# A change to a kernel

A Trainium2 kernel in raw Bass. Each change is traced through the code before it is run; then its result is given, and at the end why.

## The inputs

From the reference program:

~~~python
D_MODEL = 1024
BATCH = 1
SEQ = 256
DEPTH = 2
PLE_DIM = 256
MLA_HEADS = 8
MLA_NOPE = 64
MLA_ROPE = 32
MLA_V = 64
MLA_QK = MLA_NOPE + MLA_ROPE
MLA_Q_LORA = 384
MLA_KV_LORA = 128
ROPE_THETA = 10000.0
Q_BLOCK = 128
FNET_GROUPS = 4
GQA_Q_HEADS = 8
GQA_KV_HEADS = 2
GQA_GROUP = GQA_Q_HEADS // GQA_KV_HEADS
GQA_HEAD_DIM = 64
WINDOW = 128
WIN_BLOCK = 128
FFN_DIM = -(-8 * D_MODEL // (3 * 256)) * 256
RMS_EPS = 1e-6
IN_SPLITS = (MLA_Q_LORA, MLA_KV_LORA, MLA_ROPE,
             GQA_Q_HEADS * GQA_HEAD_DIM, GQA_KV_HEADS * GQA_HEAD_DIM, GQA_KV_HEADS * GQA_HEAD_DIM,
             D_MODEL, D_MODEL, D_MODEL)
IN_COLS = sum(IN_SPLITS)
N_HEADS = 16
HEAD_DIM = 64
ATTN_DIM = N_HEADS * HEAD_DIM
ROT_DIM = HEAD_DIM // 4
ROPE_THETA_2 = 500000.0
D_FF = 2816
FFN_RESIDUAL_WEIGHT = 0.5
N_A_LAYERS = DEPTH // 2
N_B_LAYERS = DEPTH - N_A_LAYERS
DILATION_PAIRS = ((128, 1), (512, 4), (2048, 16))
MOBA_BLOCK = 256
MOBA_TOPK = 3
MOBA_Q_CHUNK = 32
def setup_inputs(seed=0):
    out = dict(first_inputs(seed))
    for name, value in second_inputs(seed + 1).items():
        if name != "x":
            out[name + "_2"] = value
    return out
def setup_inputs(seed=0):
    import zlib
    import numpy as np
    out = dict(_drawn_inputs(seed))
    spreads = {}
    factors = {'mla_q_norm': 3.635,
     'gqa_sink': 5.743,
     'ffn1_norm_2': 8.0,
     'mix_norm_2': 8.0,
     'ffn2_norm_2': 8.0,
     'kv_norm_2': 8.0,
     'final_norm_2': 2.727}
    for name, (base, spread) in spreads.items():
        noise = np.random.default_rng([zlib.crc32(name.encode()), seed]).standard_normal(out[name].shape)
        drawn = base * np.exp(spread * noise) if base else spread * noise
        out[name] = __import__('jax').numpy.asarray(drawn.astype(out[name].dtype))
    for name, factor in factors.items():
        out[name] = (out[name] * factor).astype(out[name].dtype)
    return out
~~~

## The kernel

This version passes the check below. Parts that the changes do not touch are left out, as marked.

~~~python
import math
from contextlib import ExitStack
import numpy as np
import concourse.bass as bass
from concourse import mybir
P = 128
S = 256
T = S // P
D = 1024
DT = D // P
DEPTH = 2
PLE = 256
EPS = 1e-6
H1 = 8
NOPE, ROPE, VD = 64, 32, 64
# ... lines 16 to 29 left out
NCH = FFN // CH
# ... lines 31 to 46 left out
U_OUT, U_PROJ, U_FFN, U_PGATE, UNITS1 = 30, 34, 35, 68, 72
# ... lines 48 to 53 left out
HF_Z, HF_UQ, HF_UKV, HF_F, HF_GB, HF_BB, HF_GA, HF_BA, HF_GC, HF_BC, HF_OUT, HF_PROJ, HF_DOWN, HF_PG = (
# ... lines 55 to 58 left out
TN_MIX, TN_C, TN_QC, TN_KC, TN_Q, TN_K, TN_HEAD, TN_P, TN_MERGE, TN_FFN, TN_HID, TN_PLE = (
# ... lines 60 to 69 left out
CLASSES = {
    "half": (HALF1, HALF2),
# ... lines 72 to 78 left out
AHEAD_ONE, AHEAD_TWO = 6, 3
BASE = 1
BY_DMA = ("landed", "gain_in", "aux_in")
PER_LAYER = dict(
    landed=32 * UNITS1 // SLOTS, hi=UNITS1, lo=UNITS1,
    half_done=len(HALF1), turn_done=len(TURN1), score_done=2 * H1, gu_done=2 * NCH, pair_done=H1,
    half_hi=3 * FGROUPS, turn_hi=TURN_HI1.count("1"), pair_hi=H1,
    squared=14, inverse=14, gain_in=48, aux_in=32, silu=2 * NCH,
    h_ready=6, c_ready=2, x_ready=6, e_ready=2, merged=2,
# ... lines 88 to 90 left out
for _c, (_one, _) in CLASSES.items():
# ... lines 92 to 95 left out
def unit_ends():
# ... lines 97 to 104 left out
    def ffn(gu, hf):
        out = [*plain(1), ("gu_done", gu + 2)]
        for c in range(1, NCH):
            out += [*plain(1), ("gu_done", gu + 2 * c + 2), *plain(1)]
        return [*out, ("half_done", hf + 2)]
# ... lines 110 to 116 left out
    for units, hf in ((4, HF_GA), (2, HF_BA), (4, HF_GC), (2, HF_BC),
                      (4, HF_OUT), (1, HF_PROJ)):
        one += wide(units, hf)
    one += ffn(0, HF_DOWN) + wide(4, HF_PG)
# ... lines 121 to 124 left out
    two = ffn(0, 0) + wide(4, 2) + wide(4, 4) + values(6) + wide(4, 10)
    two += ffn(2 * NCH, 12) + wide(4, 14) + ffn(4 * NCH, 16)
    two += wide(4, 18) + values(20) + wide(4, 24) + ffn(6 * NCH, 26)
# ... lines 128 to 130 left out
    def __init__(self, before=None, amid=None, rest=None, seam=False):
        self.before = before or (lambda t, kt: None)
# ... lines 133 to 136 left out
class Place:
# ... lines 138 to 140 left out
    def at(self, name, n):
        key = {"landed": "landed", "gain_in": "gain_in"}.get(name.rstrip("0123456789"), name)
        per = PER_LAYER[key]
        if self.layer is None:
            v = DEPTH * per + n
        elif n >= 0:
            v = self.layer * per + n
        else:
            assert DEPTH == 2
            v = self.layer * (per + n)
        if self.chunk is not None:
            v = v + self.chunk * PER_CHUNK[key]
        return v if key in BY_DMA else v + BASE
    def read(self, cls, k):
        one, two = CLASSES[cls]
        if self.layer is None and k >= 0:
            return two[k], f"{cls}_read_{two[k]}", two[: k + 1].count(two[k])
        if k >= 0:
            return one[k], f"{cls}_read_{one[k]}", one[: k + 1].count(one[k])
        e = one[len(one) + k]
        return e, f"{cls}_read_{e}", one[: len(one) + k + 1].count(e) - one.count(e)
# ... lines 162 to 168 left out
def two_blocks(nc, A, out):
    ctx = ExitStack()
    with ctx:
# ... lines 172 to 179 left out
        xs = sb("xs", [P, T, D])
        h = sb("h", [P, T * D])
        act_hi = sb("act_hi", [P, DT, S], F32R)
        act_lo = sb("act_lo", [P, DT, S], F32R)
        gains = sb("gains", [P, 2, D])
# ... lines 185 to 193 left out
        stat = sb("stat", [P, 16, 2])
# ... lines 195 to 241 left out
        ps = ctx.enter_context(nc.psum_tensor("ps", [P, 8, 512], F32))
        hq = h[:, 0:T * H1 * QK].rearrange("p (t h c) -> p t h c", t=T, h=H1)
        ht = h[:, :].rearrange("p (t n) -> p t n", t=T)
# ... lines 245 to 250 left out
        def sem(name):
            if name not in sems:
                sems[name] = ctx.enter_context(nc.semaphore(name))
            return sems[name]
# ... lines 255 to 272 left out
        def _(sp):
# ... lines 274 to 317 left out
            sp.dma_start(xs[:, 0, :], A["x"][0, 0:P, :]).then_inc(s_in["x0"], 16)
            with sp.Fori(0, DEPTH) as li:
# ... lines 320 to 349 left out
                ffn_units(U_FFN, ("w_ffn_gate", "w_ffn_up", "w_ffn_down"), li)
                for j in range(4):
                    wide(U_PGATE + j, "w_ple_gate", li, 2 * j)
# ... lines 353 to 390 left out
            for t in range(T):
                sp.wait_ge(sem("result"), t + 1)
                sp.dma_start(out[0, t * P:(t + 1) * P, :], ht[:, t, :]).then_inc(s_in["out"], 16)
            sp.wait_ge(s_in["out"], 16 * T)
        @blk.tensor
        def _(pe):
            w = Place()
            def free_before(cls, k):
                _, name, n = w.read(cls, k - 2)
                pe.wait_ge(sem(name), w.at(name, n))
            def was_read(cls, k):
                _, name, n = w.read(cls, k)
# ... lines 403 to 438 left out
            def turn(k, src, n, rows=P, dst=None):
                free_before("turn", k)
                bank = ps[:, 2 + k % 2, :]
                for j in range(n):
                    last = nc.tensor.transpose(bank[0:rows, j * P:(j + 1) * P], src(j), ident[:, :])
                last.then_inc(sem("turn_done"), 1)
            def stay_warm(n):
                for _ in range(n):
                    nc.tensor.transpose(ps[:, 0, 0:P], ident[:, :], ident[:, :])
            def rows(k, name, n, src=None, ahead=AHEAD_TWO, first_turned=False):
                src = ht if src is None else src
                turned = [first_turned, False]
                def turn_tile(t):
                    if not turned[t]:
                        turned[t] = True
                        pe.wait_ge(sem(name), w.at(name, n + t + 1))
                        for g in range(2):
                            turn(k + 2 * t + g, lambda j: src[:, t, (4 * g + j) * P:(4 * g + j + 1) * P], 4)
                def before(t, kt):
                    if kt == 0:
                        turn_tile(t)
                    if kt % 4 == 0:
                        turn_hi_there(k + 2 * t + kt // 4)
                def amid(t, kt):
                    if kt == ahead:
                        turn_tile(1)
                def rest(t, kt):
                    if kt % 4 == 0:
                        was_read("turn", k + 2 * t + kt // 4)
                return Ready(before, amid, rest, True), turn_tile
            def wide_job(u, units, hf, hi, lo, ready=None, late=None):
                for j0 in range(0, units, 2):
                    for t in range(T):
                        for j in range(j0, min(j0 + 2, units)):
                            if j == 0:
                                free_before("half", hf + t)
                            if late and (j, t) == (units - 1, T - 1):
                                late()
                            vh, vl = u_view(whi, u + j, 2, D), u_view(wlo, u + j, 2, D)
                            outs = [ps[:, 4 + 2 * t + n, :] for n in range(2)]
                            last = unit_product(u + j, t, 2 * j,
                                                [(outs, hi[:, 2 * j + k, t * P:(t + 1) * P], lo[:, 2 * j + k, t * P:(t + 1) * P],
                                                  [vh[:, k, n * 512:(n + 1) * 512] for n in range(2)],
                                                  [vl[:, k, n * 512:(n + 1) * 512] for n in range(2)]) for k in range(2)],
                                                j == 0, j == units - 1, ready)
                            if j == units - 1:
                                last.then_inc(sem("half_done"), 1)
                            elif t == T - 1:
                                last.then_inc(sem("used"), 1)
            def ffn(u, gu, tn, hf, ready, between=None):
                def gate_up(u, gu, ready=None):
                    def tile(t, units=range(2)):
                        if 0 in units:
                            free_before("gu", gu + t)
                        for j in units:
                            vh, vl = u_view(whi, u + j, 4, 512), u_view(wlo, u + j, 4, 512)
                            last = unit_product(u + j, t, 4 * j,
                                                [([ps[:, t, :]], act_hi[:, 4 * j + k, t * P:(t + 1) * P],
                                                  act_lo[:, 4 * j + k, t * P:(t + 1) * P], [vh[:, k, :]], [vl[:, k, :]])
# ... lines 498 to 507 left out
                def down(u, tn, tiles=range(T), start=False, stop=False, between=None):
# ... lines 509 to 511 left out
                    for t in tiles:
                        if start:
                            free_before("half", hf + t)
                            if w.layer is not None:
                                was_read("half", hf - 1)
# ... lines 517 to 523 left out
                            last.then_inc(sem("half_done"), 1)
# ... lines 525 to 552 left out
            def head(i, sc, tn, q, k, v, causal):
                rows = q[0].shape[0]
# ... lines 555 to 596 left out
            def attend(heads, values, others):
                n = len(heads)
                for s in range(n):
                    if 1 <= s < n - 1:
                        heads[s + 1][0]()
                    if s == 2:
                        was_read("half", values + T - 1)
                    if s == 2 + n // 2:
                        was_read("half", values + 2 * T - 1)
# ... lines 606 to 626 left out
            def layer1():
                ready = rows(TN_MIX, "h_ready", 0, ahead=AHEAD_ONE, first_turned=True)[0]
                for c in range(3):
                    cols = Z_CUTS[c + 1] - Z_CUTS[c]
                    for t in range(T):
# ... lines 632 to 635 left out
                        free_before("half", HF_Z + 2 * c + t)
                        for j in range(2):
                            u = U_Z + 2 * c + j
                            vh, vl = u_view(whi, u, 4, cols), u_view(wlo, u, 4, cols)
                            last = unit_product(u, t, 4 * j,
                                                [([ps[:, 4 + 2 * t, 0:cols]], act_hi[:, 4 * j + k, t * P:(t + 1) * P],
                                                  act_lo[:, 4 * j + k, t * P:(t + 1) * P], [vh[:, k, :]], [vl[:, k, :]])
# ... lines 643 to 645 left out
                        last.then_inc(sem("half_done"), 1)
                cols = H1 * QK // 2
                for j in range(2):
# ... lines 649 to 651 left out
                    for t in range(T):
                        free_before("half", HF_UQ + 2 * j + t)
# ... lines 654 to 658 left out
                        last.then_inc(sem("half_done"), 1)
                was_read("half", HF_Z + 5)
# ... lines 661 to 667 left out
                for t in range(T):
                    free_before("half", HF_UKV + t)
# ... lines 670 to 673 left out
                    last.then_inc(sem("half_done"), 1)
                dh, dl = u_view(whi, U_DFT, 2, 3 * S), u_view(wlo, U_DFT, 2, 3 * S)
                def over_width(g):
                    for t in range(T):
                        hf = HF_F + 3 * g + t
                        free_before("half", hf)
                        last = product([([ps[:, 4 + 2 * (hf % 2), :]], act_hi[:, 2 * g + k, t * P:(t + 1) * P],
                                         act_lo[:, 2 * g + k, t * P:(t + 1) * P],
                                         [dh[:, k, 0:2 * S]], [dl[:, k, 0:2 * S]]) for k in range(2)], True, True)
                        last.then_inc(sem("half_done"), 1)
                def over_tokens(g):
                    hf = HF_F + 3 * g + 2
                    free_before("half", hf)
                    for t in range(T):
                        was_read("half", HF_F + 3 * g + t)
# ... lines 689 to 697 left out
                    last.then_inc(sem("half_done"), 1)
# ... lines 699 to 705 left out
                was_read("half", HF_UKV + 1)
# ... lines 707 to 721 left out
                def half_job(i, hi, lo, tiles=range(T)):
# ... lines 723 to 725 left out
                    for t in tiles:
                        hf = HF_GB + 2 * c + t
                        if j == 0:
                            free_before("half", hf)
# ... lines 730 to 733 left out
                            last.then_inc(sem("half_done"), 1)
# ... lines 735 to 739 left out
                others += [lambda i=i: half_job(i, act_hi, act_lo) for i in range(4)]
                branch = [lambda i=i: half_job(i, four_hi, four_lo) for i in range(4, 7)]
                branch += [lambda t=t: half_job(7, four_hi, four_lo, (t,)) for t in range(T)]
                def first_branch():
                    was_read("half", HF_F + 3 * FGROUPS - 1)
                    branch[0]()
                others += [first_branch, *branch[1:]]
                attend_beside(heads, others)
                def last_head(t, kt):
                    if (t, kt) == (0, 1):
                        heads[-1][2]()
                def pairs_read(t, kt):
                    if kt == 0:
                        was_read("pair", H1 - T + t)
                wide_job(U_GATE_A, 4, HF_GA, act_hi, act_lo, Ready(pairs_read, last_head))
                wide_job(U_BR_A, 2, HF_BA, co_hi, co_lo)
                wide_job(U_GATE_C, 4, HF_GC, act_hi, act_lo)
                pe.wait_ge(sem("aux_in"), w.at("aux_in", 32))
                for t in range(T):
                    turn(TN_P + t, lambda j: probT[:, 0, t, j * P:(j + 1) * P], PLE // P)
                merged, turn_merged = rows(TN_MERGE, "h_ready", 2)
                wide_job(U_BR_C, 2, HF_BC, oc_hi, oc_lo, late=lambda: turn_merged(0))
                wide_job(U_OUT, 4, HF_OUT, act_hi, act_lo, merged)
                for t in range(T):
                    was_read("turn", TN_P + t)
                ready, turn_first = rows(TN_FFN, "h_ready", 4, ahead=AHEAD_ONE)
                unit_there(U_PROJ)
                vh, vl = u_view(whi, U_PROJ, 2, D), u_view(wlo, U_PROJ, 2, D)
                for t in range(T):
                    if t == 1:
                        was_read("half", HF_OUT)
                    last = product([([ps[:, 4 * t + n, :] for n in range(2)],
                                     hid_hi[:, k, t * P:(t + 1) * P], hid_lo[:, k, t * P:(t + 1) * P],
                                     [vh[:, k, n * 512:(n + 1) * 512] for n in range(2)],
                                     [vl[:, k, n * 512:(n + 1) * 512] for n in range(2)]) for k in range(2)],
# ... lines 775 to 782 stand in the diff
            for s in counted:
                pe.sem_inc(s, BASE)
            pe.wait_ge(s_ident, 2)
            w.layer = 0
            rows(TN_MIX, "h_ready", 0)[1](0)
            stay_warm(WARM_START)
            with pe.Fori(0, DEPTH) as li:
                w.layer = li
                layer1()
            w.layer = None
            u, gu, tn, hf, hr = 0, 0, 0, 0, 0
            def h_rows(ahead=AHEAD_TWO):
                nonlocal tn, hr
                hr += 2
                tn += 4
                return rows(tn - 4, "h_ready", hr - 2, ahead=ahead, first_turned=tn == 4)
            def ffn_here(ready):
                nonlocal u, gu, tn, hf
                u0, gu0, tn0, hf0 = u, gu, tn, hf
                u, gu, tn, hf = u + UNITS_FFN, gu + 2 * NCH, tn + 2 * NCH, hf + 2
                if tn == len(TURN2):
                    ffn(u0, gu0, tn0, hf0, ready)
                    return None
                after, turn_after = h_rows()
                ffn(u0, gu0, tn0, hf0, ready, lambda: turn_after(0))
                return after
            def wide_here(hi, lo, ready=None, late=None):
                nonlocal u, hf
                wide_job(u, 4, hf, hi, lo, ready, late)
                u, hf = u + 4, hf + 2
            def head_turner(name, n, src):
# ... lines 814 to 838 left out
            def value_block(c, j, t, hi, lo, steps=None):
                unit, half = u + 2 * c + j, hf + 2 * c + t
                if t == 0:
                    unit_there(unit)
                if j == 0:
                    free_before("half", half)
# ... lines 845 to 852 left out
                    last.then_inc(sem("half_done"), 1)
                elif t == T - 1:
                    last.then_inc(sem("used"), 1)
            def output_block(p, pair, tiles=range(T)):
# ... lines 857 to 862 left out
                for t in tiles:
                    if p == 0:
                        free_before("half", hf + t)
# ... lines 866 to 870 left out
                        last.then_inc(sem("half_done"), 1)
# ... lines 872 to 903 left out
            wide_here(act_hi, act_lo, ready)
            turn_q, last_q = head_turner("q_ready", 1, q2)
            wide_here(act_hi, act_lo, beside({(0, 4 + e): lambda e=e: turn_q(e) for e in range(4)}))
# ... lines 907 to 917 left out
            ready = mix(heads, 0, act_hi, act_lo, beside_values(turn_k))
# ... lines 919 to 923 left out
            wide_here(act_hi, act_lo, beside({(1, 4 + e): lambda e=e: turn_k(e) for e in range(4)}, ready))
# ... lines 925 to 928 left out
        def stat_of(w, n):
            return n % PER_LAYER["squared"] if w.layer is not None else n
        def scale_of(w, n):
            c = stat_of(w, n)
            return stat[:, c, 1:2]
# ... lines 934 to 936 left out
        def _(act):
            w = Place()
            done = [0]
            def split(n):
                for _ in range(n):
                    u = done[0]
                    if w.layer is None and u == len(ENDS2):
                        return
                    act.wait_ge(landed[u % SLOTS], w.at(f"landed{u % SLOTS}", 32 * (u // SLOTS + 1)))
                    if not at_start:
                        name, k = w.end_of(u - SLOTS)
                        act.wait_ge(sem(name), w.at(name, k))
                    words = unit_words(u) if w.layer is not None else UW
                    nc.scalar.activation(whi[:, u % SLOTS, 0:words], raw[:, u % SLOTS, 0:words], ACT.Copy)\
                        .then_inc(sem("hi"), 1)
                    done[0] += 1
# ... lines 953 to 956 left out
            def turned_copy(k, dst, n=4, rows=P):
                act.wait_ge(sem("turn_done"), w.at("turn_done", k + 1))
                nc.scalar.activation(dst, ps[0:rows, 2 + k % 2, 0:n * P].rearrange("p (j c) -> p j c", j=n),
                                     ACT.Copy).then_inc(sem("turn_read_a"), 1)
            def turned_rows_hi(k, tiles=range(T), dst=act_hi):
# ... lines 962 to 964 left out
            def half_there(hf):
                act.wait_ge(sem("half_done"), w.at("half_done", hf + 1))
            def half_bank(hf, banks=1):
                return ps[:, 4 + 2 * (hf % 2):4 + 2 * (hf % 2) + banks, :].rearrange("p b n -> p (b n)")
            def square(n, src):
                words = src.shape[-1]
                act.wait_ge(sem("squared"), w.at("squared", n))
                nc.scalar.activation(junk[:, 0:words], src, ACT.Square, scale=float(words) ** -0.5,
                                     accum_out=stat[:, stat_of(w, n), 0:1])\
                    .then_inc(sem("squared"), 1)
            def inverse_there(n):
                act.wait_ge(sem("inverse"), w.at("inverse", n + 1))
            def ffn(gu, tn, norm):
                def silu(gu, t, tn=None):
                    act.wait_ge(sem("gu_done"), w.at("gu_done", gu + t + 1))
                    if tn is not None:
                        act.wait_ge(sem("turn_done"), w.at("turn_done", tn + t + 1))
                    nc.scalar.activation(hid[:, t, :], ps[:, t, 0:CH], ACT.Silu, scale=scale_of(w, norm + t))\
                        .then_inc(sem("silu"), 1)
                def hidden_hi(tn, tiles=range(T), dst=hid_hi):
                    for t in tiles:
                        turned_hi(tn + t, dst[:, :, t * P:(t + 1) * P], CH // P)
                def chunk(gu, tn):
                    silu(gu, 0, tn)
                    hidden_hi(tn)
                    split(1)
                    silu(gu, 1, tn)
                    split(2)
                inverse_there(norm)
                silu(gu, 0)
                split(1)
                inverse_there(norm + 1)
                silu(gu, 1)
                split(1)
                chunk(gu + 2, tn)
                with act.Fori(0, NCH - 3) as i:
                    w.chunk = i
                    chunk(gu + 4, tn + 2)
                w.chunk = None
                done[0] += 3 * (NCH - 4)
                last = NCH - 1
                gu, tn = gu + 2 * last, tn + 2 * last
                hidden_hi(tn - T)
                silu(gu, 0, tn - T)
                split(1)
                hidden_hi(tn, (0,), tail[:, 0])
                silu(gu, 1, tn - T)
                split(1)
                hidden_hi(tn, (1,), tail[:, 0])
            def exps(i, scale=None, sink_h=None, causal=False):
                _, nm, sm, _, es = soft_of(i)
                if causal:
                    _, name, k = w.read("score", i)
# ... lines 1018 to 1042 left out
            def layer1():
                split(1)
                for t in range(T):
                    act.wait_ge(sem("half_read_v"), w.at("half_read_v", HF_Z + t + 1))
# ... lines 1047 to 1056 left out
                for j in range(2):
                    for t in range(T):
                        half_there(HF_UQ + 2 * j + t)
                        nc.scalar.activation(h[:, t * 2 * cols + j * cols:t * 2 * cols + (j + 1) * cols],
                                             half_bank(HF_UQ + 2 * j + t)[:, 0:cols], ACT.Copy)\
# ... lines 1062 to 1066 left out
                for t in range(T):
                    half_there(HF_UKV + t)
                    kv = half_bank(HF_UKV + t, 2).rearrange("p (h c) -> p h c", h=H1)
# ... lines 1070 to 1072 left out
                def width_hi(g):
                    for t in range(T):
                        hf = HF_F + 3 * g + t
                        half_there(hf)
                        nc.scalar.activation(fa_hi[:, t, :], half_bank(hf), ACT.Identity, scale=scale_of(w, t))\
                            .then_inc(sem("half_hi"), 1)
                def tokens_hi(g):
                    hf = HF_F + 3 * g + 2
                    half_there(hf)
                    nc.scalar.activation(four_hi[:, 2 * g:2 * g + 2, :],
                                         half_bank(hf).rearrange("p (j c) -> p j c", j=2), ACT.Copy)\
# ... lines 1084 to 1094 left out
                def other(x):
# ... lines 1096 to 1104 left out
                    if x in (1, 3):
                        for t in range(T):
                            half_there(HF_GB + x - 1 + t)
                            n0 = x // 2 * (D // 2)
                            nc.scalar.activation(gate[:, t, n0:n0 + D // 2], half_bank(HF_GB + x - 1 + t),
# ... lines 1110 to 1124 left out
                for gate_hf, before in ((HF_GA, ("half_read_v", 6 + 12 + 4)), (HF_GC, ("merged", 2))):
                    split(2)
                    for t in range(T):
                        half_there(gate_hf + t)
                        act.wait_ge(sem(before[0]), w.at(before[0], before[1] - 1 + t))
                        nc.scalar.activation(gate[:, t, :], half_bank(gate_hf + t, 2), ACT.Sigmoid, scale=scale_of(w, t))\
# ... lines 1131 to 1141 left out
                def copy_proj(t):
                    half_there(HF_PROJ + t)
                    src = ps[:, 4 * t:4 * t + 2, :].rearrange("p b n -> p (b n)")
                    nc.scalar.activation(gate[:, t, :], src, ACT.Copy).then_inc(sem("half_read_a"), 1)
                def square_half(n, hf):
                    half_there(hf)
                    square(n, half_bank(hf, 2))
                def square_x(n, t, ready):
                    act.wait_ge(sem("x_ready"), w.at("x_ready", ready))
                    square(n, xs[:, t, :])
# ... lines 1152 to 1162 left out
                ffn(0, TN_HID, 8)
                square_half(10, HF_DOWN)
                split(1)
                turned_rows_hi(TN_PLE, (0,))
                square_half(11, HF_DOWN + 1)
                split(1)
                turned_rows_hi(TN_PLE, (1,))
                split(2)
                def gate_e(t):
                    half_there(HF_PG + t)
                    nc.scalar.activation(ht[:, t, :], half_bank(HF_PG + t, 2), ACT.Sigmoid)\
                        .then_inc(sem("half_read_a"), 1)
                def square_e(n, t):
                    act.wait_ge(sem("e_ready"), w.at("e_ready", t + 1))
                    square(n, ht[:, t, :])
# ... lines 1178 to 1187 left out
            act.dma_start(gains[:, 0, :], A["gains"][0:1, :].partition_broadcast(P).rearrange("p a n -> p (a n)"))\
                .then_inc(s_in["gain"], 16)
            act.dma_start(xs[:, 1, :], A["x"][0, P:S, :]).then_inc(s_in["x1"], 16)
# ... lines 1191 to 1199 left out
            square(0, xs[:, 0, :])
# ... lines 1201 to 1203 left out
            square(1, xs[:, 1, :])
# ... lines 1205 to 1215 left out
            def square_tile(ready, t):
                act.wait_ge(sem("half_read_v"), w.at("half_read_v", ready + t + 1))
                square(sq + t, xs[:, t, :])
            def next_rows(again=False, dst=act_hi):
# ... lines 1220 to 1231 left out
            def ffn_here():
                nonlocal tn, hf, gu, hv
                ffn(gu, tn, sq - T)
                tn, hf, gu, hv = tn + 2 * NCH, hf + T, gu + 2 * NCH, hv + T
            def copy_out(dst, norm, early=None, between=None):
# ... lines 1237 to 1241 left out
                for t in range(T):
                    half_there(hf + t)
                    inverse_there(norm + t)
                    nc.scalar.activation(dst[:, t, :], half_bank(hf + t, 2), ACT.Identity, scale=scale_of(w, norm + t))\
# ... lines 1246 to 1251 left out
            def copy_values(c, t, norm):
                half_there(hf + 2 * c + t)
                nc.scalar.activation(v2[:, t, c * 512:(c + 1) * 512], half_bank(hf + 2 * c + t), ACT.Identity,
# ... lines 1255 to 1311 left out
        def _(dve):
# ... lines 1313 to 1319 left out
            def split(n):
                for _ in range(n):
                    u = done[0]
                    if w.layer is None and u == len(ENDS2):
                        return
                    dve.wait_ge(sem("hi"), w.at("hi", u + 1))
                    words = unit_words(u) if w.layer is not None else UW
                    nc.vector.tensor_tensor(wlo[:, u % SLOTS, 0:words], raw[:, u % SLOTS, 0:words],
                                            whi[:, u % SLOTS, 0:words].bitcast(F32), ALU.subtract)\
                        .then_inc(sem("lo"), 1)
                    done[0] += 1
# ... lines 1331 to 1338 left out
            def turned_copy(k, dst, n=4, rows=P):
                dve.wait_ge(sem("turn_done"), w.at("turn_done", k + 1))
                nc.vector.tensor_copy(dst, ps[0:rows, 2 + k % 2, 0:n * P].rearrange("p (j c) -> p j c", j=n))\
                    .then_inc(sem("turn_read_v"), 1)
            def turned_rows_lo(k, t=None, lo=act_lo, hi=act_hi):
# ... lines 1344 to 1347 left out
            def half_there(hf):
                dve.wait_ge(sem("half_done"), w.at("half_done", hf + 1))
            def half_bank(hf, banks=1):
                return ps[:, 4 + 2 * (hf % 2):4 + 2 * (hf % 2) + banks, :].rearrange("p b n -> p (b n)")
            def scaled(n, g, dst, src, cols=None):
                dve.wait_ge(sem("inverse"), w.at("inverse", n + 1))
                dve.wait_ge(sem(f"gain_in{g % 2}"), w.at(f"gain_in{g % 2}", 16 * ((g + 1) // 2)))
                row = gains[:, g % 2, :] if cols is None else gains[:, g % 2, cols[0]:cols[1]]
                return nc.vector.scalar_tensor_tensor(dst, src, stat[:, stat_of(w, n), 1:2], row,
                                                      ALU.mult, ALU.mult)
            def gained(g, dst, src):
                dve.wait_ge(sem(f"gain_in{g % 2}"), w.at(f"gain_in{g % 2}", 16 * ((g + 1) // 2)))
                return nc.vector.tensor_tensor(dst, src, gains[:, g % 2, :], ALU.mult)
            def inverse_there(n):
                dve.wait_ge(sem("inverse"), w.at("inverse", n + 1))
            def ffn(gu, tn, norm, first=None, then=None):
                def times_up(gu, t):
                    dve.wait_ge(sem("silu"), w.at("silu", gu + t + 1))
                    nc.vector.scalar_tensor_tensor(hid[:, t, :], ps[:, t, CH:2 * CH], scale_of(w, norm + t),
                                                   hid[:, t, :], ALU.mult, ALU.mult).then_inc(sem("gu_read_v"), 1)
                def hidden_lo(tn, tiles=range(T), lo=hid_lo, hi=hid_hi):
                    for t in tiles:
                        at = (slice(None), slice(None), slice(t * P, (t + 1) * P))
                        turned_lo(tn + t, lo[at], hi[at], CH // P)
                def chunk(gu, tn):
                    times_up(gu, 0)
                    hidden_lo(tn)
                    split(1)
                    times_up(gu, 1)
                    split(2)
                inverse_there(norm)
                times_up(gu, 0)
                split(1)
                inverse_there(norm + 1)
                times_up(gu, 1)
                split(1)
                chunk(gu + 2, tn)
                with dve.Fori(0, NCH - 3) as i:
                    w.chunk = i
                    chunk(gu + 4, tn + 2)
                w.chunk = None
                done[0] += 3 * (NCH - 4)
                hi_n[0] += T * (NCH - 4)
                gu, tn = gu + 2 * (NCH - 1), tn + 2 * (NCH - 1)
                hidden_lo(tn - T)
                times_up(gu, 0)
                split(1)
                hidden_lo(tn, (0,), tail[:, 1], tail[:, 0])
                times_up(gu, 1)
                if first is not None:
                    first()
                if then is None:
                    split(1)
                hidden_lo(tn, (1,), tail[:, 1], tail[:, 0])
                if then is not None:
                    then()
            def shifts(i, add=None, scale=1.0, sink_h=None, causal=False):
                mx, nm, _, _, _ = soft_of(i)
                dve.wait_ge(sem("score_done"), w.at("score_done", i + 1))
                if add is None:
                    link(nc.vector.tensor_reduce(mx, ps[:, i % 2, :].rearrange("p (t n) -> p t n", t=T),
                                                 AX.X, ALU.max))
                    nc.vector.tensor_scalar(nm, mx, -scale, None, ALU.mult).then_inc(sem("shift"), 1)
# ... lines 1411 to 1414 left out
                if sink_h is None:
                    for t in range(T):
                        cols = (t + 1) * P if causal else S
                        last = nc.vector.tensor_tensor_reduce(
                            out=prob[:, i % PROBS, t, 0:cols], in0=ps[:, i % 2, t * S:t * S + cols],
                            in1=add[:, t, 0:cols], scale=-scale, scalar=3e38, op0=ALU.add, op1=ALU.min,
                            accum_out=nm[:, t:t + 1])
                    last.then_inc(sem("score_read_v"), 1)
                    return
                for t in range(T):
                    cols = (t + 1) * P if causal else S
                    last = nc.vector.tensor_tensor_reduce(
                        out=prob[:, i % PROBS, t, 0:cols], in0=ps[:, i % 2, t * S:t * S + cols],
                        in1=add[:, t, 0:cols], scale=scale, scalar=-3e38, op0=ALU.add, op1=ALU.max,
                        accum_out=mx[:, t:t + 1])
                last.then_inc(sem("score_read_v"), 1)
                _, name, n = w.read("score", i)
                dve.wait_ge(sem(name), w.at(name, n))
                nc.vector.tensor_scalar(nm, mx, sink[:, sink_h:sink_h + 1], -1.0, ALU.max, ALU.mult)\
                    .then_inc(sem("shift"), 1)
            def normalise(i, ready, with_sink=False, causal=False):
                _, _, sm, rs, es = soft_of(i)
                dve.wait_ge(sem(ready[0]), w.at(*ready))
                if with_sink:
                    link(nc.vector.tensor_tensor(sm, sm, es, ALU.add))
                link(nc.vector.reciprocal(rs, sm))
                for t in range(T):
                    cols = (t + 1) * P if causal else S
                    last = nc.vector.tensor_scalar(prob[:, i % PROBS, t, 0:cols], prob[:, i % PROBS, t, 0:cols],
                                                   rs[:, t:t + 1], None, ALU.mult)
                last.then_inc(sem("probs"), 1)
            def pair_lo(pair, dst, hi):
                dve.wait_ge(sem("pair_hi"), w.at("pair_hi", pair + 1))
                src = ps[:, 3 if w.layer is None else 5 + 2 * (pair % 2), 0:S]
                rest(dst, src, hi).then_inc(sem("pair_read_v"), 1)
            def residual(n, g, hf, t):
                scaled(n, g, ht[:, t, :], half_bank(hf, 2)).then_inc(sem("half_read_v"), 1)
                _, name, k = w.read("half", hf)
# ... lines 1453 to 1458 stand in the diff
            def layer1():
                nonlocal half_hi
                half_hi = 0
                def z_half(c, t):
                    hf = HF_Z + 2 * c + t
                    n0, cols = Z_CUTS[c], Z_CUTS[c + 1] - Z_CUTS[c]
                    half_there(hf)
                    if c == 0:
                        inverse_there(t)
                    nc.vector.tensor_scalar(zs[:, t, n0:n0 + cols], half_bank(hf)[:, 0:cols], scale_of(w, t), None,
                                            ALU.mult)\
                        .then_inc(sem("half_read_v"), 1)
                z_half(0, 0)
                split(1)
                z_half(0, 1)
                for t in range(T):
                    scaled(2 + 2 * t, 1, zs[:, t, 0:Q_LORA], zs[:, t, 0:Q_LORA], (0, Q_LORA))
                    scaled(3 + 2 * t, 1, zs[:, t, Q_LORA:LORA], zs[:, t, Q_LORA:LORA], (Q_LORA, LORA))\
                        .then_inc(sem("c_ready"), 1)
                split(1)
                z_half(1, 0)
                split(1)
                z_half(1, 1)
                split(1)
                z_half(2, 0)
                for t in range(T):
                    at = (slice(None), slice(None), slice(t * P, (t + 1) * P))
                    turned_lo(TN_C + t, co_lo[at], co_hi[at])
                split(1)
                z_half(2, 1)
                split(2)
                for t in range(T):
                    turned_copy(TN_KC + t, kcT[:, :, t * P:(t + 1) * P], 2)
                def width_lo(g):
                    nonlocal half_hi
                    for t in range(T):
                        half_hi += 1
                        dve.wait_ge(sem("half_hi"), w.at("half_hi", half_hi))
                        nc.vector.scalar_tensor_tensor(fa_lo[:, t, :], half_bank(HF_F + 3 * g + t), scale_of(w, t),
                                                       fa_hi[:, t, :].bitcast(F32), ALU.mult, ALU.subtract)\
                            .then_inc(sem("half_read_v"), 1)
                def tokens_lo(g):
# ... lines 1501 to 1503 left out
                    rest(four_lo[:, 2 * g:2 * g + 2, :],
                         half_bank(HF_F + 3 * g + 2).rearrange("p (j c) -> p j c", j=2),
                         four_hi[:, 2 * g:2 * g + 2, :]).then_inc(sem("half_read_v"), 1)
# ... lines 1507 to 1511 left out
                def head_shifts(i):
                    if i < H1:
                        shifts(i, scale=float(QK) ** -0.5)
                    elif i < heads:
# ... lines 1516 to 1518 left out
                        shifts(i, add=alibi[:, i % 2], scale=float(G_HD) ** -0.5, sink_h=i - H1)
                    if i < heads:
                        normalise(i, ("score_read_a", i + 1) if i < H1 else ("expd", i - H1 + 1), i >= H1)
                def other(x):
# ... lines 1523 to 1529 left out
                    for c, t in {5: ((0, 0), (0, 1)), 7: ((1, 0),), 8: ((1, 1),)}.get(x, ()):
                        hf = HF_BB + 2 * c + t
                        half_there(hf)
                        n0 = c * (D // 2)
                        times_gate(ht, t, n0, n0 + D // 2, HF_GB + 2 * c + t, half_bank(hf))
# ... lines 1535 to 1539 left out
                def times_gate(dst, t, n0, n1, gate_hf, src):
                    _, name, k = w.read("half", gate_hf)
                    dve.wait_ge(sem(name), w.at(name, k))
                    nc.vector.tensor_tensor(dst[:, t, n0:n1], gate[:, t, n0:n1], src, ALU.mult)\
                        .then_inc(sem("half_read_v"), 1)
# ... lines 1545 to 1553 left out
                    if s + 1 < heads:
                        other(s + 1)
                split(1)
                def add_branch(t, gate_hf, hf, ready):
                    half_there(hf)
                    times_gate(gate, t, 0, D, gate_hf, half_bank(hf, 2))
                    _, name, k = w.read("half", hf)
                    dve.wait_ge(sem(name), w.at(name, k))
                    nc.vector.tensor_tensor(ht[:, t, :], ht[:, t, :], gate[:, t, :], ALU.add)\
                        .then_inc(sem(ready), 1)
                split(4)
                for t in range(T):
                    add_branch(t, HF_GA + t, HF_BA + t, "merged")
                    split(1)
                split(4)
                for t in range(T):
                    at = (slice(None), slice(None), slice(t * P, (t + 1) * P))
                    turned_lo(TN_P + t, hid_lo[at], hid_hi[at], PLE // P)
                add_branch(0, HF_GC, HF_BC, "h_ready")
                turned_rows_lo(TN_MERGE, 0)
                split(1)
                add_branch(1, HF_GC + 1, HF_BC + 1, "h_ready")
                turned_rows_lo(TN_MERGE, 1)
                split(3)
                residual(6, 2, HF_OUT, 0)
                norm_x(3, 0, 1)
                split(1)
                turned_rows_lo(TN_FFN, 0)
                residual(7, 2, HF_OUT + 1, 1)
                split(1)
                norm_x(3, 1, 2)
# ... lines 1585 to 1596 stand in the diff
                    dve.wait_ge(sem(name), w.at(name, k))
                    nc.vector.tensor_tensor(ht[:, t, :], ht[:, t, :], gate[:, t, :], ALU.mult)\
                        .then_inc(sem("e_ready"), 1)
                def add_embedded(n, t):
                    link(scaled(n, 5, ht[:, t, :], ht[:, t, :]))
                    nc.vector.tensor_tensor(xs[:, t, :], xs[:, t, :], ht[:, t, :], ALU.add)\
                        .then_inc(sem("x_ready"), 1)
                embed(0)
                add_embedded(12, 0)
                norm_x(6, 0, 5)
                embed(1)
                turned_rows_lo(len(TURN1) + TN_MIX, 0)
                split(1)
                link(scaled(13, 5, ht[:, 1, :], ht[:, 1, :]))
                nc.vector.tensor_tensor(xs[:, 1, :], xs[:, 1, :], ht[:, 1, :], ALU.add)\
                    .then_inc(sem("x_ready"), 1)
                norm_x(6, 1, 6)
                split(1)
                turned_rows_lo(len(TURN1) + TN_MIX, 1)
            def turn_of(i):
                return TN_HEAD + i if w.layer is not None else head_turns[i]
            half_hi = 0
            w.layer = 0
            dve.wait_ge(s_in["gain"], 16)
            dve.wait_ge(s_in["x0"], 16)
            nc.vector.tensor_tensor(ht[:, 0, :], xs[:, 0, :], gains[:, 0, :], ALU.mult).then_inc(sem("h_ready"), 1)
            turned_rows_lo(TN_MIX, 0)
            dve.wait_ge(s_in["x1"], 16)
            nc.vector.tensor_tensor(ht[:, 1, :], xs[:, 1, :], gains[:, 0, :], ALU.mult).then_inc(sem("h_ready"), 1)
            split(2)
# ... lines 1627 to 1639 left out
            for t in range(T):
                parts(nc.vector.tensor_scalar(mask[:, t, :], kf[:, 0, :], posf[:, 1, t:t + 1], 4096.0,
                                              ALU.subtract, ALU.mult))
                parts(nc.vector.tensor_scalar(df[:, t, :], kf[:, 1, :], posf[:, 2, t:t + 1], None, ALU.subtract))
            dve.wait_ge(s_parts, n_parts[0])
            for t in range(T):
                parts(nc.vector.tensor_tensor(df[:, t, :], df[:, t, :], mask[:, t, :], ALU.add))
            dve.wait_ge(s_parts, n_parts[0])
            for t in range(T):
                parts(nc.vector.scalar_tensor_tensor(mask[:, t, :], df[:, t, :], -1.0, df[:, t, :],
                                                     ALU.mult, ALU.max))
# ... lines 1651 to 1664 left out
            def norm_tile(t, added=None):
                if added is not None:
                    _, name, k = w.read("half", added)
                    dve.wait_ge(sem(name), w.at(name, k))
                gained(n // 2, ht[:, t, :], xs[:, t, :]).then_inc(sem("h_ready"), 1)
            def add_tile(t, scale):
                half_there(hf + t)
                if scale is None:
                    nc.vector.tensor_tensor(xs[:, t, :], xs[:, t, :], half_bank(hf + t, 2), ALU.add)\
                        .then_inc(sem("half_read_v"), 1)
                else:
                    nc.vector.scalar_tensor_tensor(xs[:, t, :], half_bank(hf + t, 2), scale, xs[:, t, :],
                                                   ALU.mult, ALU.add).then_inc(sem("half_read_v"), 1)
            def add_and_norm(scale=None, lo=act_lo, hi=act_hi):
# ... lines 1679 to 1691 left out
            def ffn_here():
# ... lines 1693 to 1696 left out
                ffn(gu, tn, n - T, lambda: add_tile(0, 0.5), first_norm)
# ... lines 1698 to 1706 left out
            def attend(sc, mask_n):
# ... lines 1708 to 1711 left out
                for s in range(H2 + 3):
                    if s < H2:
                        shifts(sc + s, add=mask, scale=float(HD2) ** -0.5, causal=True)
# ... lines 1715 to 1751 left out
            for t in range(T):
                if t:
                    add_tile(t, 0.5)
                scaled(n + t, n // 2, ht[:, t, :], xs[:, t, :]).then_inc(sem("result"), 1)
        @blk.gpsimd
        def _(pool):
# ... lines 1758 to 1763 left out
            def inverse(n):
                pool.wait_ge(sem("squared"), w.at("squared", n + 1))
                c = stat_of(w, n)
                link(nc.gpsimd.tensor_tensor(stat[:, c, 1:2], stat[:, c, 0:1], eps[:, :], ALU.add))
                nc.gpsimd.tensor_tensor(stat[:, c, 1:2], stat[:, c, 1:2], half_pow[:, :], ALU.pow)\
                    .then_inc(sem("inverse"), 1)
            def load_gain(row, slot, after=None):
                if after is not None:
                    pool.wait_ge(sem(after[0]), w.at(*after))
                pool.dma_start(gains[:, slot, :], A["gains"][bass.ds(row, 1), :].partition_broadcast(P)
                               .rearrange("p a n -> p (a n)")).then_inc(sem(f"gain_in{slot}"), 16)
            def rotate(src, dst, c, s, n_heads, half, ready):
                tiles = src[0].shape[1]
                words = tiles * n_heads * half
# ... lines 1778 to 1780 left out
                shape = [P, tiles, n_heads, half]
                cb = c.unsqueeze(2).to_broadcast(shape)
                sb_ = s.unsqueeze(2).to_broadcast(shape)
                for k, (x, y) in enumerate(((src[0], cb), (src[1], sb_), (src[0], sb_), (src[1], cb))):
                    last = nc.gpsimd.tensor_tensor(prod[k], x, y, ALU.mult)
# ... lines 1786 to 1789 left out
                for t in range(tiles):
                    nc.gpsimd.tensor_tensor(dst[0][:, t], a[:, t], b[:, t], ALU.subtract)
                    last = nc.gpsimd.tensor_tensor(dst[1][:, t], c_[:, t], d[:, t], ALU.add)
                last.then_inc(sem(ready), 1)
            def layer1(li):
# ... lines 1795 to 1801 left out
                pool.wait_ge(sem("half_read_v"), w.at("half_read_v", HF_Z + 6))
# ... lines 1803 to 1818 left out
                for i in range(H1):
                    if i >= 2:
                        pool.wait_ge(sem("score_read_v"), w.at("score_read_v", i - 1))
                    nc.gpsimd.tensor_tensor(alibi[:, i % 2], mask[:, :, :],
                                            slopes[:, i:i + 1].unsqueeze(2).to_broadcast([P, T, S]),
                                            ALU.mult).then_inc(sem("alibi"), 1)
# ... lines 1825 to 1836 left out
                load_gain(li * 6 + 4, 0, ("x_ready", 2))
# ... lines 1838 to 1840 left out
                load_gain(li * 6 + 6, 0, ("x_ready", 4))
                for n in range(12, 16):
                    inverse(n)
                load_gain(li * 6 + 7, 1, ("x_ready", 6))
# ... lines 1845 to 1871 left out
            for t in range(T):
                table(nc.gpsimd.tensor_scalar(angle[:, t, :], freq[:, :], posf[:, 0, t:t + 1], None, ALU.mult))
# ... lines 1874 to 1878 left out
            for which in range(2):
# ... lines 1880 to 1882 left out
                table(nc.gpsimd.tensor_scalar(turns_, angle, 1.0 / two_pi, quarter, ALU.mult, ALU.add))
                table(nc.gpsimd.tensor_scalar(turns_, turns_, magic, None, ALU.add))
                table(nc.gpsimd.tensor_scalar(turns_, turns_, magic, None, ALU.subtract))
                src = angle
                for part in (part1, part2, part3):
                    table(nc.gpsimd.tensor_scalar(whole, turns_, -part, None, ALU.mult))
                    table(nc.gpsimd.tensor_tensor(near, whole, src, ALU.add))
                    src = near
                table(nc.gpsimd.tensor_scalar(near, near, quarter * two_pi, 3.141592, ALU.add, ALU.min))
# ... lines 1892 to 1941 left out
def host_constants():
# ... lines 1943 to 1946 left out
    half = ROPE // 2
    freq1 = (np.float32(THETA1) ** (-np.arange(half, dtype=np.float32) / np.float32(half)))
    freq1 = freq1.astype(np.float32).reshape(1, half)
    half = ROT // 2
    freq2 = (np.float32(THETA2) ** (-np.arange(half, dtype=np.float32) / np.float32(half))).astype(np.float32)
# ... lines 1952 to 1965 left out
def device_arrays(inputs):
    arrays = {n: np.ascontiguousarray(inputs[n]) for n in ("x", "p", "positions", "gqa_sink", *_WEIGHTS)}
    rows = []
    for i in range(DEPTH):
# ... lines 1970 to 1972 left out
        rows += [inputs["norm_mix_pre"][i], latent, inputs["norm_mix_post"][i], inputs["norm_ffn_pre"][i],
                 inputs["norm_ffn_post"][i], inputs["norm_ple"][i]]
    for i in range(DEPTH):
        rows += [inputs["ffn1_norm_2"][i], inputs["mix_norm_2"][i], inputs["ffn2_norm_2"][i]]
        if i == 0:
            rows.append(inputs["kv_norm_2"])
    rows.append(inputs["final_norm_2"])
    arrays["gains"] = np.stack([np.asarray(r, np.float32) for r in rows])
# ... lines 1981 to 1993 left out
~~~

## The check

Each version is built for the chip and then run in the instruction-level simulator with its race detector on. The run must end, and the outputs must be finite and agree with the reference within bounds. A version can fail by a data race, a semaphore race, a deadlock, NaN or inf, wrong values, a read of memory that it has not written, or a refusal by the build. The simulator fills memory that was never written with NaN and refuses most reads of bytes that still belong to an earlier tile.

## Change 1, to the kernel above

~~~diff
--- before.py
+++ after.py
@@ -775,8 +775,9 @@
                                    True, True, amid=(lambda i: turn_first(0) if i == 1 else None) if t == 0 else None)
                     last.then_inc(sem("half_done"), 1)
                 was_read("half", HF_PROJ)
-                ffn(U_FFN, 0, TN_HID, HF_DOWN, ready)
-                wide_job(U_PGATE, 4, HF_PG, act_hi, act_lo, rows(TN_PLE, "x_ready", 2, xs)[0])
+                ready_embed, turn_embed = rows(TN_PLE, "x_ready", 2, xs)
+                ffn(U_FFN, 0, TN_HID, HF_DOWN, ready, lambda: turn_embed(0))
+                wide_job(U_PGATE, 4, HF_PG, act_hi, act_lo, ready_embed)
                 stay_warm(WARM_LONG)
                 rows(len(TURN1) + TN_MIX, "h_ready", PER_LAYER["h_ready"])[1](0)
                 stay_warm(WARM_SHORT)
@@ -1453,6 +1454,17 @@
                 dve.wait_ge(sem(name), w.at(name, k))
                 nc.vector.tensor_tensor(xs[:, t, :], xs[:, t, :], ht[:, t, :], ALU.add)\
                     .then_inc(sem("x_ready"), 1)
+            def gained_half(g, hf, t):
+                dve.wait_ge(sem(f"gain_in{g % 2}"), w.at(f"gain_in{g % 2}", 16 * ((g + 1) // 2)))
+                half_there(hf)
+                nc.vector.tensor_tensor(ht[:, t, :], half_bank(hf, 2), gains[:, g % 2, :], ALU.mult)\
+                    .then_inc(sem("half_read_v"), 1)
+            def add_inverse(n, hf, t):
+                _, name, k = w.read("half", hf)
+                dve.wait_ge(sem(name), w.at(name, k))
+                inverse_there(n)
+                nc.vector.scalar_tensor_tensor(xs[:, t, :], ht[:, t, :], stat[:, stat_of(w, n), 1:2], xs[:, t, :],
+                                               ALU.mult, ALU.add).then_inc(sem("x_ready"), 1)
             def norm_x(g, t, ready):
                 dve.wait_ge(sem("x_ready"), w.at("x_ready", ready))
                 gained(g, ht[:, t, :], xs[:, t, :]).then_inc(sem("h_ready"), 1)
@@ -1585,12 +1597,14 @@
                 turned_rows_lo(TN_FFN, 1)
                 split(1)
                 ffn(0, TN_HID, 8)
-                residual(10, 4, HF_DOWN, 0)
+                gained_half(4, HF_DOWN, 0)
+                add_inverse(10, HF_DOWN, 0)
+                split(1)
                 turned_rows_lo(TN_PLE, 0)
-                split(1)
-                residual(11, 4, HF_DOWN + 1, 1)
-                split(1)
+                gained_half(4, HF_DOWN + 1, 1)
+                add_inverse(11, HF_DOWN + 1, 1)
                 turned_rows_lo(TN_PLE, 1)
+                split(1)
                 split(2)
                 def embed(t):
                     _, name, k = w.read("half", HF_PG + t)
~~~

### Trace

1. The hunks, in order.
 - PE, layer 1: `rows(TN_PLE, "x_ready", 2, xs)` is built before `ffn`. `turn_embed(0)` becomes its `between`, and `wide_job(U_PGATE...)` takes `ready_embed`. Touched: turn banks 2 and 3, `xs`, `x_ready`.
 - DVE helpers: `gained_half` reads the half banks and gain slot 0, writes `ht`, and increments `half_read_v`. `add_inverse` reads `ht`, `stat` and `xs`, writes `xs`, and increments `x_ready`.
 - DVE, layer 1: two `residual` calls become four helper calls. The first `split(1)` moves before `turned_rows_lo(TN_PLE, 0)`, the second after `turned_rows_lo(TN_PLE, 1)`.

2. PE: does `turn_embed(0)` wait for something behind it? It waits for `x_ready` at n+t+1 = 3. The FFN residual adds of tiles 0 and 1 give `x_ready` 1 and 2, and `add_inverse(10, ...)` gives 3. That needs `half_done` at HF_DOWN+1, `squared` 11 and `inverse` 11. The body of `down`, where `between` is called, is left out. The second block also hands `lambda: turn_after(0)` to this `ffn`. There the DVE runs `first` (`add_tile(0, 0.5)`, which waits for tile 0's half) before `hidden_lo(tn, (1,), ...)`, and `then` (`first_norm`) after it. In layer 1 the new DVE work follows that same `hidden_lo`. Neither `gained_half` nor `add_inverse` for tile 0 needs tile 1's half.

3. Turn slots: `free_before("turn", TN_PLE)` and the next one wait for reads of the two tail hidden turns. ACT's `hidden_hi(tn, (1,), ...)` and DVE's `hidden_lo(tn, (1,), ...)` both precede the ops that raise `x_ready` to 3, so banks 2 and 3 free up. `before(0, 0)` then skips tile 0 because `turned[0]` is true, so the turn count is unchanged.

4. The moved splits: does PE need a lo unit that DVE now splits too late? `amid` turns tile 1 at kt = 3. In `wide_job` kt = 2j+k, so that lies in unit U_PGATE+1 = 69, and 70 units must be split by then. Let L be the number split on entry to a layer, with 72 per layer.
 - After `ffn` the DVE splits 1+1+2+1+1 = 6, so `ffn` ends at 66+L.
 - With NCH = (68-35)/3 = 11, `ffn` itself splits 2+3+8·3+2 = 31, so it starts at 35+L.
 - If L = 2, `ffn` ends at 68 and one split gives 69, one short of 70. The second split would stand behind `turned_rows_lo(TN_PLE, 1)`, which is a cycle.

5. Step 4's L = 2 has to be tested against the passing code. After `turned_rows_lo(TN_MERGE, 1)` come splits 3+1+1+1 = 6 before `ffn`, so 29+L units are split at that turn. `merged` also turns tile 1 at kt = 3, in unit U_OUT+1 = 31, which needs 32 units. Hence L ≥ 3. The TN_FFN turn, at kt = 6 in unit 36, reaches 34+L = 37 with L = 3, again just enough. The second block's first `ffn` agrees: 30 splits come before `add_tile(0, 0.5)`, which needs 33. The missing initial split lies in left-out lines, but the passing version forces it. Now `ffn` ends at 69 and the first `split(1)` makes 70, enough for kt = 3. The suspected cycle is gone.

6. Does the earlier first split block tile 0? ACT already runs `split(1)` before `turned_rows_hi(TN_PLE, (0,))`, and the lo rows need those hi rows. DVE's wait on `hi` therefore adds no new kind of dependency. Units 70 and 71 are split before `embed(0)`, giving 73 ≥ 72.

7. `gained_half`: gain slot 4 % 2 = 0, wait value 16·(5//2) = 32, the value `scaled` used for g = 4. The slot is reloaded only after `("x_ready", 4)`, past both gained reads. The operands are one PSUM input and one SBUF input with an SBUF output, legal on VectorE. `ht[:, t, :]` is written before `add_inverse` reads it, and `w.read("half", hf)` supplies that wait. The reader list is left out, but the old `residual` used the same lookup after its `half_read_v` increment.

8. Removed waits: `residual` called `scaled`, whose first line is `dve.wait_ge(sem("inverse"), w.at("inverse", n + 1))`. That wait stood before the PSUM read. It now stands only in `add_inverse`, after the read. What did it order? ACT runs `square_half(10, HF_DOWN)`: `half_there(hf)`, then `ACT.Square` over `half_bank(hf, 2)`. Its completion raises `squared`, Pool's `inverse(10)` follows, and only then did DVE read the banks. The old chain kept ACT and DVE apart.

9. In the new version both start from `half_done` = HF_DOWN+1. For hf = HF_DOWN, `half_bank(hf, 2)` names the same two banks on both engines, all 128 partitions and 1024 columns. ACT arrives after `hidden_hi(tn, (1,), tail[:, 0])`, DVE after the matching `hidden_lo`. ACT has no wait for `half_read_v` of this half, and DVE has none for `squared`. `squared` at 10 in `square` concerns earlier squares only. The two whole-bank reads are unordered and likely overlap. Tile 1 repeats this at HF_DOWN+1.

10. Is a pair of reads harmless? The Trainium skill's PSUM page says no: ScalarE and VectorE reading one bank × quadrant together raises `PSUM_COLLISION`, with wrong data for colliding readers, and reads against reads are included. Elsewhere the printed pairs are ordered: `times_up` waits for `silu`, `width_lo` for `half_hi`, `pair_lo` for `pair_hi`. This is the one printed place where such a pair loses its order.

11. PE overwriting before ACT's square ends: `half_read_v` alone no longer implies the square. HF_PG tile 0 starts only after `x_ready` 3, and tile 1 after `x_ready` 4 through `turn_tile(1)`. Both follow `inverse`, hence `squared`, so the PE writes remain ordered.

12. Values: (half · gain) · inverse + x is the old product regrouped, within rounding. `xs` is next written by `add_embedded`, behind the PLE turns and gate matmuls.

13. Weighing: the split move closes by the count in step 5, and the new `between` by step 2 as far as lines show. What remains is the unordered ACT/DVE read of the HF_DOWN banks, met at the first layer's FFN end. The forecast is a PSUM bank conflict. The doubt is whether the detector reports a conflict made of reads only; if not, the version should pass.

Verdict before the run: it fails with a data race (chance of passing: 45 in 100).

### Result

The version failed with a data race.

~~~text
PsumBankConflict: PSUM bank conflict (core 0): DVE READ(ps) and the earlier Activation READ(ps) both use PSUM bank 4, partitions 0-31, and nothing orders them: the earlier instruction is Activation instruction #248 and engine DVE is only synchronized with Activation instructions through #247.
Prior Instruction I-7436 : ACT Activation wait:S[squared]>=R[Activation_tmp_7285] out=[dt.float32@prob_set:[[1536, 128], [1, 1024]], dt.float32@stat_set+20:[[32, 128], [1, 1]]] in=[dt.float32@ps_set+2048:[[4096, 128], [1, 1024]], 0, 0.03125, 0] func=ActivationFunctionType.Square  update:S[squared]++1
Current Instruction I-9373 : DVE TensorTensor wait:S[half_done]>=R[DVE_tmp_9370] out=[dt.float32@h_set:[[2048, 128], [1, 1024]]] in=[dt.float32@ps_set+2048:[[4096, 128], [1, 1024]], dt.float32@gains_set:[[2048, 128], [1, 1024]]] op=AluOpType.mult  update:S[half_read_v]++1
~~~

## Trying a fix

Steps 8 to 10 found this fault. Activation instruction #248, I-7436, is the `Square` of `square_half(10, HF_DOWN)`; DVE's I-9373 is the multiply of `gained_half`. It waits on `half_done` alone, so nothing orders the two reads of PSUM bank 4. The repair supplies a wait for `squared` ahead of the read.

~~~diff
--- before.py
+++ after.py
@@ -1455,5 +1455,6 @@
                 nc.vector.tensor_tensor(xs[:, t, :], xs[:, t, :], ht[:, t, :], ALU.add)\
                     .then_inc(sem("x_ready"), 1)
-            def gained_half(g, hf, t):
+            def gained_half(n, g, hf, t):
+                dve.wait_ge(sem("squared"), w.at("squared", n + 1))
                 dve.wait_ge(sem(f"gain_in{g % 2}"), w.at(f"gain_in{g % 2}", 16 * ((g + 1) // 2)))
                 half_there(hf)
@@ -1598,9 +1599,9 @@
                 split(1)
                 ffn(0, TN_HID, 8)
-                gained_half(4, HF_DOWN, 0)
+                gained_half(10, 4, HF_DOWN, 0)
                 add_inverse(10, HF_DOWN, 0)
                 split(1)
                 turned_rows_lo(TN_PLE, 0)
-                gained_half(4, HF_DOWN + 1, 1)
+                gained_half(11, 4, HF_DOWN + 1, 1)
                 add_inverse(11, HF_DOWN + 1, 1)
                 turned_rows_lo(TN_PLE, 1)
~~~

For both tiles DVE now reads the banks only after the counted `Square`, while the gain multiply still precedes the wait for `inverse`. No cycle is added: `add_inverse`, the next helper, already needs `inverse(n)`, which waits for the same `squared` count. Later squares on ACT follow the counted ones, so the count is safe. The remaining risk is a hidden fault in the earlier turn or the moved splits, where left-out lines carry part of the order. Chance of passing: 84 in 100.

The patched version passed the check.

The run confirms the repair under the check; the patched version was not run on a chip. The patch cures the fault and gives up only the overlap of DVE's read with ACT's `Square`; the gain multiply may still run beside Pool's `inverse`. The forecast's hidden-fault risk rested on left-out lines.

## Why change 1 failed

The Trainium skill's PSUM page gives the rule: ScalarE and VectorE reading one bank × quadrant at once collide, reads against reads included. Before the change, `scaled` waited for `inverse` ahead of the PSUM read, and `inverse` follows `squared`. A chip would be harmed whenever the reads overlap, with status 1004 and wrong read data. That timing is not run.

The trace in hindsight. The forecast was right. Steps 8 and 9 decided it, and step 10 supplied the rule that two reads count. The result settles the doubt in step 13 about a conflict "made of reads only": the detector reports it. One statement in step 2 is false, without effect on the verdict: `x_ready` 1 and 2 come from `residual(6, 2, HF_OUT, 0)` and `residual(7, 2, HF_OUT + 1, 1)`, the adds of the mixer output, while the FFN residual adds are the ones that give 3 and 4. Recounted, the DVE `ffn` splits 2+3+24+2 = 31 units, and L ≥ 3 follows from unit 31 needing 32 units split, so the moved splits do not block. The patched version keeps those moves and the new `between`. Step 2 leaned on the left-out body of `down`, step 5 on left-out initial splits, and step 7 on the left-out reader list.

To carry over. When a fused VectorE read of PSUM is divided so that a wait moves to its second half, check whether that wait also kept the first read apart from a ScalarE read of the same bank. Reads by ScalarE and VectorE of one PSUM bank and quadrant still need an order; reads of different banks or quadrants do not collide.
